# Reordering of the ScalarE and VectorE work at the start of the second feed-forward layer: first units, token sums and weight rounding

A Trainium2 kernel in raw Bass, reviewed for correctness before it was run.

## The reference

~~~python
import jax, jax.numpy as jnp
from jax import lax
import numpy as np
D_MODEL = 1024
BATCH = 1
SEQ = 512
DEPTH = 1
D_MIX = D_MODEL
GLA_WIDTH = D_MIX // 2
GLA_HEADS = 4
GLA_DV = GLA_WIDTH // GLA_HEADS
GLA_DK = GLA_DV // 2
GLA_KW = GLA_HEADS * GLA_DK
GLA_GATE_RANK = 16
GLA_TAU = 16.0
GLA_CHUNK = 64
ATT_WIDTH = D_MIX - GLA_WIDTH
ATT_HEADS = 8
ATT_HD = ATT_WIDTH // ATT_HEADS
ROT_DIM = ATT_HD // 4
ROPE_THETA = 500000.0
DILATED_PATTERNS = ((128, 1), (512, 4), (2048, 16))
ATT_BLOCK = 128
D_FF = 2816
EPS = 1e-6
IN_SIZES = (GLA_KW, GLA_KW, GLA_WIDTH, GLA_WIDTH, GLA_GATE_RANK, ATT_WIDTH, ATT_WIDTH, ATT_WIDTH)
D_IN = GLA_KW * 2 + GLA_WIDTH * 2 + GLA_GATE_RANK + ATT_WIDTH * 3
kernel_name = "hymba_gla_dilated_macaron_layer"
def rms_norm(x, g):
    xf = x.astype(jnp.float32)
    y = xf * lax.rsqrt(jnp.mean(xf * xf, axis=-1, keepdims=True) + EPS)
    return (y * g.astype(jnp.float32)).astype(x.dtype)
def swiglu(x, w1, w3, w2):
    return (jax.nn.silu(x @ w1) * (x @ w3)) @ w2
def rope_tables(positions):
    inv_freq = ROPE_THETA ** (-jnp.arange(0, ROT_DIM, 2, dtype=jnp.float32) / ROT_DIM)
    ang = positions.astype(jnp.float32)[..., None] * inv_freq
    return jnp.cos(ang)[:, :, None, :], jnp.sin(ang)[:, :, None, :]
def rope_partial(t, cos, sin):
    half = ROT_DIM // 2
    cos = cos.astype(t.dtype)
    sin = sin.astype(t.dtype)
    t1 = t[..., :half]
    t2 = t[..., half:ROT_DIM]
    return jnp.concatenate([t1 * cos - t2 * sin, t2 * cos + t1 * sin, t[..., ROT_DIM:]], axis=-1)
def gla_chunked(q, k, v, log_a):
    B, H, S, dk = q.shape
    dv = v.shape[-1]
    n = S // GLA_CHUNK
    def chunks(t):
        return t.astype(jnp.float32).reshape(B, H, n, GLA_CHUNK, t.shape[-1])
    q, k, v, g = chunks(q), chunks(k), chunks(v), chunks(log_a)
    b = jnp.cumsum(g, axis=3)
    b_last = b[:, :, :, -1:, :]
    q_dec = q * jnp.exp(b)
    k_inv = k * jnp.exp(-b)
    k_tail = k * jnp.exp(b_last - b)
    causal = jnp.tril(jnp.ones((GLA_CHUNK, GLA_CHUNK), dtype=bool))
    a = jnp.where(causal, jnp.einsum('bhnid,bhnjd->bhnij', q_dec, k_inv), 0.0)
    o_intra = jnp.einsum('bhnij,bhnje->bhnie', a, v)
    u = jnp.einsum('bhnjd,bhnje->bhnde', k_tail, v)
    decay = jnp.exp(b_last[:, :, :, 0, :])
    def step(state, inp):
        dec_c, u_c = inp
        return dec_c[..., None] * state + u_c, state
    init = jnp.zeros((B, H, dk, dv), jnp.float32)
    _, s_prev = lax.scan(step, init, (jnp.moveaxis(decay, 2, 0), jnp.moveaxis(u, 2, 0)))
    s_prev = jnp.moveaxis(s_prev, 0, 2)
    o_inter = jnp.einsum('bhnid,bhnde->bhnie', q_dec, s_prev)
    return (o_intra + o_inter).reshape(B, H, S, dv)
def dilated_branch(q, k, v, window, dilation):
    B, H, S, hd = q.shape
    L = S // dilation
    span = window // dilation
    nb = -(-L // ATT_BLOCK)
    Lp = nb * ATT_BLOCK
    def to_blocks(t):
        t = t.reshape(B, H, L, dilation, hd).transpose(0, 1, 3, 2, 4)
        t = jnp.pad(t, ((0, 0), (0, 0), (0, 0), (0, Lp - L), (0, 0)))
        return t.reshape(B, H, dilation, nb, ATT_BLOCK, hd)
    qb, kb, vb = to_blocks(q), to_blocks(k), to_blocks(v)
    shift = ((0, 0), (0, 0), (0, 0), (1, 0), (0, 0), (0, 0))
    kk = jnp.concatenate([jnp.pad(kb[:, :, :, :-1], shift), kb], axis=4)
    vv = jnp.concatenate([jnp.pad(vb[:, :, :, :-1], shift), vb], axis=4)
    s = jnp.einsum('bhrnqd,bhrnkd->bhrnqk', qb, kk).astype(jnp.float32)
    blk = jnp.arange(nb)[:, None, None]
    qi = jnp.arange(ATT_BLOCK)[None, :, None] + ATT_BLOCK
    ki = jnp.arange(2 * ATT_BLOCK)[None, None, :]
    dist = qi - ki
    mask = (dist >= 0) & (dist <= span) & (blk * ATT_BLOCK + ki - ATT_BLOCK >= 0)
    s = jnp.where(mask, s, -jnp.inf)
    m = jnp.max(s, axis=-1, keepdims=True)
    p = jnp.exp(s - m)
    den = jnp.sum(p, axis=-1, keepdims=True)
    o = jnp.einsum('bhrnqk,bhrnkd->bhrnqd', p.astype(v.dtype), vv).astype(jnp.float32) / den
    lse = (m + jnp.log(den))[..., 0]
    o = o.reshape(B, H, dilation, Lp, hd)[:, :, :, :L].transpose(0, 1, 3, 2, 4).reshape(B, H, S, hd)
    lse = lse.reshape(B, H, dilation, Lp)[:, :, :, :L].transpose(0, 1, 3, 2).reshape(B, H, S)
    return o, lse
def dilated_attention(q, k, v):
    outs, lses = [], []
    for window, dilation in DILATED_PATTERNS:
        o, lse = dilated_branch(q, k, v, window, dilation)
        outs.append(o)
        lses.append(lse)
    w = jax.nn.softmax(jnp.stack(lses, axis=0), axis=0)
    return jnp.sum(w[..., None] * jnp.stack(outs, axis=0), axis=0)
def setup_inputs(seed: int = 0) -> dict:
    key = jax.random.key(seed)
    ks = jax.random.split(key, 20)
    f32 = jnp.float32
    def nrm(k, shape, fan_in):
        return jax.random.normal(k, shape, f32) * (fan_in ** -0.5)
    def gain(k, shape):
        return 1.0 + 0.02 * jax.random.normal(k, shape, f32)
    x = jax.random.normal(ks[0], (BATCH, SEQ, D_MODEL), f32)
    positions = jnp.broadcast_to(jnp.arange(SEQ, dtype=jnp.int32)[None, :], (BATCH, SEQ))
    return {
        "x": x,
        "positions": positions,
        "ffn1_norm": gain(ks[1], (DEPTH, D_MODEL)),
        "ffn1_w1": nrm(ks[2], (DEPTH, D_MODEL, D_FF), D_MODEL),
        "ffn1_w3": nrm(ks[3], (DEPTH, D_MODEL, D_FF), D_MODEL),
        "ffn1_w2": nrm(ks[4], (DEPTH, D_FF, D_MODEL), D_FF),
        "mix_norm": gain(ks[5], (DEPTH, D_MODEL)),
        "w_in": nrm(ks[6], (DEPTH, D_MODEL, D_IN), D_MODEL),
        "gla_w_a2": nrm(ks[7], (DEPTH, GLA_GATE_RANK, GLA_KW), GLA_GATE_RANK),
        "gla_b_a": 0.01 * jax.random.normal(ks[8], (DEPTH, GLA_KW), f32),
        "gla_out_norm": gain(ks[9], (DEPTH, GLA_WIDTH)),
        "att_out_norm": gain(ks[10], (DEPTH, ATT_WIDTH)),
        "w_out": nrm(ks[11], (DEPTH, D_MIX, D_MODEL), D_MIX),
        "ffn2_norm": gain(ks[12], (DEPTH, D_MODEL)),
        "ffn2_w1": nrm(ks[13], (DEPTH, D_MODEL, D_FF), D_MODEL),
        "ffn2_w3": nrm(ks[14], (DEPTH, D_MODEL, D_FF), D_MODEL),
        "ffn2_w2": nrm(ks[15], (DEPTH, D_FF, D_MODEL), D_FF),
        "final_norm": gain(ks[16], (D_MODEL,)),
    }
def reference(x, positions, ffn1_norm, ffn1_w1, ffn1_w3, ffn1_w2, mix_norm, w_in, gla_w_a2, gla_b_a,
              gla_out_norm, att_out_norm, w_out, ffn2_norm, ffn2_w1, ffn2_w3, ffn2_w2, final_norm):
    B, S, _ = x.shape
    cos, sin = rope_tables(positions)
    offsets = []
    acc = 0
    for size in IN_SIZES[:-1]:
        acc += size
        offsets.append(acc)
    for l in range(DEPTH):
        x = x + 0.5 * swiglu(rms_norm(x, ffn1_norm[l]), ffn1_w1[l], ffn1_w3[l], ffn1_w2[l])
        h = rms_norm(x, mix_norm[l])
        proj = h @ w_in[l]
        gq, gk, gv, gr, ga, aq, ak, av = jnp.split(proj, offsets, axis=-1)
        def heads(t, nh):
            return t.reshape(B, S, nh, -1).transpose(0, 2, 1, 3)
        log_a = jax.nn.log_sigmoid((ga @ gla_w_a2[l] + gla_b_a[l]).astype(jnp.float32)) / GLA_TAU
        o_gla = gla_chunked(heads(gq, GLA_HEADS) * (GLA_DK ** -0.5), heads(gk, GLA_HEADS),
                            heads(gv, GLA_HEADS), heads(log_a, GLA_HEADS))
        o_gla = rms_norm(o_gla, gla_out_norm[l].reshape(GLA_HEADS, 1, GLA_DV))
        o_gla = o_gla.transpose(0, 2, 1, 3).reshape(B, S, GLA_WIDTH).astype(x.dtype) * jax.nn.silu(gr)
        q = rope_partial(aq.reshape(B, S, ATT_HEADS, ATT_HD), cos, sin) * (ATT_HD ** -0.5)
        k = rope_partial(ak.reshape(B, S, ATT_HEADS, ATT_HD), cos, sin)
        v = av.reshape(B, S, ATT_HEADS, ATT_HD)
        o_att = dilated_attention(q.transpose(0, 2, 1, 3), k.transpose(0, 2, 1, 3), v.transpose(0, 2, 1, 3))
        o_att = o_att.transpose(0, 2, 1, 3).reshape(B, S, ATT_WIDTH)
        o_att = rms_norm(o_att, att_out_norm[l]).astype(x.dtype)
        x = x + jnp.concatenate([o_gla, o_att], axis=-1) @ w_out[l]
        x = x + 0.5 * swiglu(rms_norm(x, ffn2_norm[l]), ffn2_w1[l], ffn2_w3[l], ffn2_w2[l])
    return rms_norm(x, final_norm)
_drawn_inputs = setup_inputs
def setup_inputs(seed=0):
    import zlib
    import numpy as np
    out = dict(_drawn_inputs(seed))
    spreads = {}
    factors = {'ffn1_norm': 4.655,
     'gla_b_a': 25.91,
     'gla_out_norm': 156.916,
     'att_out_norm': 87.273,
     'ffn2_norm': 25.359,
     'final_norm': 23.348}
    for name, (base, spread) in spreads.items():
        noise = np.random.default_rng([zlib.crc32(name.encode()), seed]).standard_normal(out[name].shape)
        drawn = base * np.exp(spread * noise) if base else spread * noise
        out[name] = __import__('jax').numpy.asarray(drawn.astype(out[name].dtype))
    for name, factor in factors.items():
        out[name] = (out[name] * factor).astype(out[name].dtype)
    return out
~~~

## The kernel before

This version passed the check below.

Parts that the change does not touch are left out, as marked.

~~~python
import math
from contextlib import ExitStack
import numpy as np
import concourse.bass as bass
from concourse import mybir
F32 = mybir.dt.float32
F32R = mybir.dt.float32r
I32 = mybir.dt.int32
U32 = mybir.dt.uint32
ALU = mybir.AluOpType
ACT = mybir.ActivationFunctionType
P = 128
D = 1024
S = 512
KC = D // P
ST = S // P
D_FF = 2816
FT = D_FF // P
PARTS = ((0, 12), (12, 22))
GLA_W, GLA_H, GLA_DV, GLA_DK, GLA_KW, GLA_RANK, CHUNK = 512, 4, 128, 64, 256, 16, 64
ATT_W, ATT_H, HD, ROT = 512, 8, 64, 16
NCH = S // CHUNK
EPS = 1e-6
THETA = 500000.0
PATTERNS = ((128, 1), (512, 4), (2048, 16))
GQ, GK, GV, GR, GA, AQ, AK, AV = 0, 256, 512, 1024, 1536, 1552, 2064, 2576
T_GQ, T_GK, T_GR, T_AQ, T_AK, T_GA = 0, 2, 4, 8, 9, 16
UP_W, A_W, V_W = 2 * D, 2 * D, 4 * S
FFN_UNITS = FT + 2 * KC
FFN_TILES = 2 * FT + 2 * KC
MIX_UNITS = 4 + 2 + 2 + 4 + 4
GA_COLS = 32
MIX_TILES = 1 + 16 + 8 + 8
BANK_CREDIT = 4
LAST_KC = PARTS[1][1] - PARTS[1][0]
LAST_UNITS, STAIR = LAST_KC // 2, 4
WARM = 9
FIRST_SQUARES = 3
SEVEN = {(0, 0): (5, 6, 7, 8, 9, 10, 11), (0, 12): tuple(range(10)), (2, 0): tuple(range(3, 12)),
         (2, 12): tuple(range(10))}
TOKEN_SUMS = {0: {1: (1,), 2: (2, 3)}, 2: {0: (2, 3)}}
PAIRS = KC // 2
QUAD = 4 * P
B22_AT, B21_AT, B11_AT, B12_AT = 0, QUAD, 2 * QUAD, 3 * QUAD
UP_AT = {(0, 0): B11_AT, (0, 1): B12_AT, (1, 0): B21_AT, (1, 1): B22_AT}
G_FFN1, G_MIX, G_FFN2, G_FINAL, G_GLA, G_ATT, G_BA = 0, 8, 16, 24, 32, 36, 40
N_GAINS = 42
C_ID, C_ONE, C_FREQ, C_SGN, C_EPS = 0, 128, 256, 257, 258
N_CONST = 259
M_STRIP, M_TRI, M_SCAN = 0, 512, 1024
N_MASKS = 1536
ATT_TILES = ((0, 1), (2,), (3,))
PER_PAIR = len(ATT_TILES)
ATT_STEPS = PER_PAIR * ATT_H // 2
HALF = S // 2
PROB_BUFS = 3
MOVES = 16
MOVES_BEFORE = {2: range(0, 5), 3: range(5, 11), 4: range(11, MOVES)}
SHARED_FROM = 8
NORM = {0: 0, 2: 2}
OUT_BANKS = (0, 1, 4, 5, 2, 3, 6, 7)
OUT_GROUP = 4
TILE_STEPS = (0, 1, 2, 4, 5, 7)
HEAD_STEPS = (0, 0, 1, 1, 2, 3, 4, 4, 5, 6)
PART_STEPS = (7, 8, 10, 11, 12, 13, 13, 14)
MAGIC = 1.5 * 2.0 ** 23
TWO_PI = (6.28125, 0.00193500518798828125, 2 * math.pi - 6.28125 - 0.00193500518798828125)
SCORE_SCALE = HD ** -0.5
FAR = -1e30
def layer_program(nc, xw_dram, positions, gains_in, up1, down1, w_proj, w_ga, w_v, w_a2, w_o, up2, down2,
                  const_in, masks_in, final_gain, out):
    ctx = ExitStack()
    with ctx:
        def sb(name, shape, dt=F32, scope=ctx):
            return scope.enter_context(nc.sbuf_tensor(name, shape, dt))
        def sem(name):
            return ctx.enter_context(nc.semaphore(name))
# ... lines 78 to 180 left out
        ps = [ctx.enter_context(nc.psum_tensor(f"bank{b}", [P, S], F32)) for b in range(8)]
# ... lines 182 to 313 left out
        U_LAST = 2 * FFN_UNITS + MIX_UNITS - KC
        N_UNITS = U_LAST + LAST_UNITS
        T_LAST = 2 * FFN_TILES + MIX_TILES - KC
# ... lines 317 to 335 left out
        def in_tokens(layer, kind, a):
            return layer == 2 and kind == "down" and a > 0
        def ffn_phases(u0, t0):
            out = []
            for a, b in PARTS:
# ... lines 341 to 382 left out
        def _(sp):
# ... lines 384 to 413 left out
            ffn(0, up1, down1)
            sp.wait_ge(tile_out, BANK_CREDIT + FFN_TILES - KC)
            sp.dma_start(masks[:], masks_in).then_inc(masks_landed, 16)
            sp.dma_start(raw_ga[:].rearrange("p k c -> p (k c)"), w_ga).then_inc(ga_in, 16)
# ... lines 418 to 433 left out
        def _(pool):
# ... lines 435 to 443 left out
            step(nc.gpsimd.tensor_scalar(ang[:], ang[:], const[:, C_FREQ:C_FREQ + 1], None, ALU.mult))
            pool.wait_ge(tile_out, BANK_CREDIT + 2 * PARTS[0][1])
            for table, quarter in ((rope_s, 0.0), (rope_c, 0.25)):
                step(nc.gpsimd.tensor_scalar(turn, ang[:], 1 / (2 * math.pi), quarter, ALU.mult, ALU.add))
# ... lines 448 to 464 left out
        def _(act):
            def split(u, i, size):
                act.wait_ge(w_in[u % 2], 16 * (u // 2 + 1) + 16 * i)
                nc.scalar.activation(w_hi[slot_of(u)][:, 0:size], raw[u % 2][:, 0:size], ACT.Copy).then_inc(w_round, 1)
            def round_raw(u, side):
                act.wait_ge(w_in[u % 2], 16 * (u // 2 + 1))
                hi = w_hi[(first_half[u] + side) % 2]
# ... lines 472 to 474 left out
                else:
                    nc.scalar.activation(hi[:, 0:QUAD], raw[u % 2][:, B22_AT:B22_AT + QUAD], ACT.Copy)
            def round_sums(u, side):
                act.wait_ge(w_sums, 4 * sevens.index(u) + 4)
                hi = w_hi[(first_half[u] + side) % 2]
# ... lines 480 to 489 left out
            def split_next(u, i, tiles):
                if isinstance(i, int):
                    u, i = u + 2 * i, 0
                    if split_count(u) + 1 < len(halves):
                        act.wait_ge(tile_done, tiles)
                        round_half(split_count(u) + 1)
                else:
                    act.wait_ge(tile_done, tiles)
                    split(u + 2, i, unit_size(u + 2))
            def round_h(layer, m, col):
# ... lines 500 to 514 left out
            def move_blocks(n):
# ... lines 516 to 521 left out
                ).then_inc(x_moved, 16)
            def scale_pair(layer, p):
                done, gain = PAIRS * (layer // 2) + p, G_FFN2 if layer else G_FFN1
                if p:
# ... lines 526 to 532 left out
                ins.then_inc(h_scaled, 1)
            def round_pair(layer, p):
                act.wait_ge(sums_step, 3 * (PAIRS * (layer // 2) + p) + 3)
                nc.scalar.activation(tok_sums[1 + layer // 2][:, p, 0, :, :], spare(4, 8), ACT.Copy).then_inc(sums_round, 1)
            def ffn(layer, base, tbase, g_hi, gate, prod, next_gain):
                gb = FT * (layer // 2)
                for kind, u0, t0, n, a in ffn_phases(base, tbase):
                    def silu(f):
                        if u0 + f in sevens:
                            act.wait_ge(gate_scaled, sevens.index(u0 + f) + 1)
                        else:
                            act.wait_ge(tile_out, BANK_CREDIT + t0 + 2 * f + 1)
                        nc.scalar.activation(gate[:], gate[:], ACT.Silu).then_inc(silu_done, 1)
                    def round_g(f):
                        if u0 + f in sevens:
                            act.wait_ge(up_half, 2 * sevens.index(u0 + f) + 2)
                        act.wait_ge(tile_out, BANK_CREDIT + t0 + 2 * f + 2)
                        nc.scalar.activation(g_hi[:, f, :], prod[:], ACT.Copy).then_inc(g_round, 1)
                    def snap(f, term):
                        s, bank = sevens.index(u0 + f), 2 * (f % 2)
                        act.wait_ge(term_done, 4 * s + term + 1)
                        if term == 0 and s >= 2:
                            act.wait_ge(gate_scaled, s - 1)
                        if term == 0 and layer == 0 and a:
                            act.wait_ge(ang_sin, 2)
                        if term == 1 and s:
                            act.wait_ge(up_half, 2 * s - 1)
                        where = (ps[bank + 1][:, 0:HALF], ps[bank][:, HALF:S], ps[bank + 1][:, 0:HALF],
                                 ps[bank + 1][:, 0:HALF])[term]
                        to = (snap_gate[s % 2][:, 0:HALF], snap_up[:, 0:HALF], snap_gate[s % 2][:, HALF:S],
                              snap_up[:, HALF:S])[term]
                        nc.scalar.activation(to, where, ACT.Copy).then_inc(snap_taken, 1)
                    def up_phase():
                        made = TOKEN_SUMS[layer] if a == 0 else {}
                        for f in range(n + 1):
                            seven = f < n and u0 + f in sevens
                            pairs, coming = made.get(f - 1, ()), made.get(f, ())
                            if u0 == 0 and f == 2:
                                silu(0)
                                split_next(1, 0, t0 + 4)
                                round_pair(0, 0)
                                round_g(0)
                            elif u0 == 0 and f == 1:
                                scale_pair(0, coming[0])
                                continue
                            turning = seven and f and u0 + f - 1 not in sevens
                            if f:
                                if not turning and (u0 + f - 1 not in sevens or f == n):
                                    silu(f - 1)
                                if f == n:
                                    round_g(f - 1)
                                if not (u0 == 0 and f == 2):
                                    split_next(u0 + f - 1, 0, t0 + 2 * f)
                            if seven:
                                snap(f, 0)
                            if turning or f and u0 + f - 1 in sevens and f < n:
                                silu(f - 1)
                            if seven:
                                snap(f, 1)
# ... lines 592 to 612 left out
                    def down(i, j):
                        m = 2 * i + j
                        if a:
                            act.wait_ge(tile_out, BANK_CREDIT + t0 + m + 1)
                            if layer == 0:
                                round_h(1, m, next_gain)
                            square_x(layer + 1, m)
                            if layer == 0 and isinstance(i, int) and m == KC - 1:
                                round_squares(1)
                        split_next(u0 + j, i, t0 + m + 1)
                    if in_tokens(layer, kind, a):
                        continue
                    if kind == "up":
                        if a == 0:
                            n_sum = NORM[layer]
                            round_squares(n_sum)
                            if layer:
                                split_next(u0 - 1, 0, t0)
                                round_pair(layer, 0)
                                scale_pair(layer, 1)
                            else:
                                scale_pair(0, 0)
                            act.wait_ge(sums_done, n_sum + 1)
                            nc.scalar.activation(rstd[:], ps[6][:], ACT.Ln, bias=const[:, C_EPS:C_EPS + 1],
                                                 scale=1.0 / D).then_inc(sums_out, 1)
                            act.wait_ge(sums_out, n_sum + 1)
                            nc.scalar.activation(rstd[:], rstd[:], ACT.Exp, scale=-0.5).then_inc(rstd_done, 1)
                            if layer:
                                round_pair(layer, 1)
                        up_phase()
                        continue
                    with act.Fori(0, n // 2 - 1) as i:
                        for j in range(2):
                            down(i, j)
                    for j in range(2):
                        if j and layer == 0 and a:
                            nc.scalar.activation(wa2_hi[:], wa2[:], ACT.Copy).then_inc(wa2_round, 1)
                        down(n // 2 - 1, j)
            act.dma_start(gains[:].rearrange("p n a -> p (n a)"), gains_in).then_inc(gains_in_sem, 16)
            for m in range(KC):
                act.wait_ge(xw_in[m] if m < KC - 1 else w_in[0], 16)
                nc.scalar.activation(w_hi[0][:, first_cols(m)], x[:, m, S:S + 2 * P],
                                     ACT.Copy).then_inc(first_round if m < KC - 1 else w_round, 1)
                if m == 0:
                    act.wait_ge(gains_in_sem, 16)
                round_h(0, m, G_FFN1)
            def square_first(m):
                nc.scalar.activation(first_squares[m], x[:, m, 0:S], ACT.Square).then_inc(first_sq, 1)
            for m in range(FIRST_SQUARES):
                square_first(m)
            split(1, 0, unit_size(1))
            for m in range(FIRST_SQUARES, KC):
                square_first(m)
            split_next(0, 0, 2)
# ... lines 667 to 671 left out
            nc.scalar.activation(rope_c[:], rope_c[:], ACT.Sin).then_inc(rope_tab, 1)
            act.wait_ge(tile_done, T_MIX + 2)
            nc.scalar.activation(gate_in[:, 0, :], ps[4][:], ACT.Copy).then_inc(gate_round, 1)
            root(1)
            U, T = U_MIX - 1, T_MIX
# ... lines 677 to 700 left out
            for n in range(4):
                act.wait_ge(tile_out, BANK_CREDIT + T + 9)
                nc.scalar.activation(projT[:, T_GR + n, :], projT[:, T_GR + n, :], ACT.Silu).then_inc(gr_done, 1)
            act.wait_ge(v_half, 1)
# ... lines 705 to 714 left out
            def move_tile(n, w):
                t = T + 17 + 2 * n + w
                act.wait_ge(tile_done, t + 1)
                act.wait_ge(tile_out, BANK_CREDIT + t)
                nc.scalar.activation(projT[:, T_AQ + 2 * n + w, :], ps[w][:], ACT.Copy).then_inc(tile_out, 1)
            def square_gla(g):
# ... lines 721 to 742 left out
            def round_quarter(u, q, tiles):
                cols = slice(q * S, q * S + S)
                if q == 0:
                    act.wait_ge(tile_done, tiles)
                    act.wait_ge(w_in[u % 2], 16 * (u // 2 + 1))
                nc.scalar.activation(w_hi[slot_of(u)][:, cols], raw[u % 2][:, cols],
# ... lines 749 to 805 left out
            UO, TO = U + 13, T + 25
# ... lines 807 to 817 left out
            for m in range(6):
                if m == OUT_GROUP - 1:
                    split_next(UO + 2, 0, TO + OUT_GROUP)
                act.wait_ge(tile_out, BANK_CREDIT + TO + m + 1)
                round_h(2, m, G_FFN2)
                square_x(2, m)
            scale_pair(2, 0)
            act.wait_ge(tile_out, BANK_CREDIT + TO + 7)
            square_x(2, 6)
            act.wait_ge(h_free, 1)
            round_h(2, 6, G_FFN2)
            act.wait_ge(tile_out, BANK_CREDIT + TO + 8)
            round_h(2, 7, G_FFN2)
            square_x(2, 7)
# ... lines 832 to 862 left out
        def _(dve):
# ... lines 864 to 938 left out
            def reciprocal_root(root, n, out):
                dve.wait_ge(root_done, root)
                nc.vector.reciprocal(out, out).then_inc(rstd_done, 1)
                dve.wait_ge(rstd_done, n + 1)
            def sum_pair(layer, p):
                made = 3 * (PAIRS * (layer // 2) + p)
                dve.wait_ge(h_scaled, PAIRS * (layer // 2) + p + 1)
                if p:
                    dve.wait_ge(sums_ready, made // 3)
                b12 = spare(1, 2)
                nc.vector.tensor_tensor(spare(4, 7, 2), spare(0, 4, 3), b12.broadcast_to([P, 2, HALF]),
                                        ALU.subtract).then_inc(sums_step, 1)
                dve.wait_ge(sums_step, made + 1)
                nc.vector.scalar_tensor_tensor(spare(5, 6), spare(4, 5), -1.0, spare(3, 4),
                                               ALU.mult, ALU.subtract).then_inc(sums_step, 1)
                dve.wait_ge(sums_step, made + 2)
                nc.vector.scalar_tensor_tensor(spare(7, 8), spare(5, 6), -1.0, spare(2, 3),
                                               ALU.mult, ALU.subtract).then_inc(sums_step, 1)
            def low_pair(layer, p):
                sums = tok_sums[1 + layer // 2]
                dve.wait_ge(sums_round, PAIRS * (layer // 2) + p + 1)
                nc.vector.tensor_tensor(sums[:, p, 1, :, :], spare(4, 8), sums[:, p, 0, :, :].bitcast(F32),
                                        ALU.subtract).then_inc(sums_ready, 1)
            def ffn(layer, base, tbase, g_hi, g_lo, gate, prod, next_gain):
                gb = FT * (layer // 2)
                for kind, u0, t0, n, a in ffn_phases(base, tbase):
                    if in_tokens(layer, kind, a):
                        continue
                    def gate_of_eight(f):
                        t, bank = t0 + 2 * f, 4 if u0 + f == 0 else 2 * (f % 2)
                        dve.wait_ge(tile_done, t + 1)
                        nc.vector.tensor_tensor(gate[:], ps[bank][:], rstd[:], ALU.mult).then_inc(tile_out, 1)
                    def product_of_eight(f):
                        t, bank = t0 + 2 * f, 4 if u0 + f == 0 else 2 * (f % 2)
                        dve.wait_ge(tile_done, t + 2)
                        dve.wait_ge(silu_done, gb + a + f + 1)
                        nc.vector.tensor_tensor(prod[:], ps[bank + 1][:], gate[:], ALU.mult).then_inc(tile_out, 1)
                    def gate_of_seven(f):
                        s, t, bank = sevens.index(u0 + f), t0 + 2 * f, 2 * (f % 2)
                        dve.wait_ge(tile_done, t + 1)
                        dve.wait_ge(snap_taken, 4 * s + 3)
                        nc.vector.tensor_tensor(gate[:], ps[bank][:], snap_gate[s % 2], ALU.add).then_inc(tile_out, 1)
                        dve.wait_ge(tile_out, BANK_CREDIT + t + 1)
                        nc.vector.tensor_tensor(gate[:], gate[:], rstd[:], ALU.mult).then_inc(gate_scaled, 1)
                        dve.wait_ge(snap_taken, 4 * s + 4)
                        nc.vector.tensor_tensor(prod[:, HALF:S], snap_up[:, 0:HALF], snap_up[:, HALF:S],
                                                ALU.add).then_inc(up_half, 1)
                    def product_of_seven(f):
                        s, t, bank = sevens.index(u0 + f), t0 + 2 * f, 2 * (f % 2)
                        dve.wait_ge(silu_done, gb + a + f + 1)
                        dve.wait_ge(up_half, 2 * s + 1)
                        nc.vector.scalar_tensor_tensor(prod[:, HALF:S], prod[:, HALF:S], -1.0, gate[:, HALF:S],
                                                       ALU.mult, ALU.mult).then_inc(up_half, 1)
                        dve.wait_ge(tile_done, t + 2)
                        nc.vector.scalar_tensor_tensor(prod[:, 0:HALF], ps[bank + 1][:, 0:HALF], -1.0, gate[:, 0:HALF],
                                                       ALU.mult, ALU.mult).then_inc(tile_out, 1)
                    def low_g(f):
                        dve.wait_ge(g_round, gb + a + f + 1)
                        nc.vector.tensor_tensor(g_lo[:, f, :], prod[:], g_hi[:, f, :].bitcast(F32),
                                                ALU.subtract).then_inc(g_ready, 1)
                        dve.wait_ge(g_ready, gb + a + f + 1)
                    def up_phase():
                        made = TOKEN_SUMS[layer] if a == 0 else {}
                        for f in range(n + 1):
                            seven = f < n and u0 + f in sevens
                            pairs = made.get(f - 1, ())
                            summed = False
                            if f:
                                if u0 + f - 1 in sevens:
                                    gate_of_seven(f - 1)
                                    if f < n:
                                        split_next(u0 + f - 1, 0)
                                    product_of_seven(f - 1)
                                else:
                                    gate_of_eight(f - 1)
                                    if layer and a == 0 and f == 1:
                                        low_pair(layer, 1)
                                    if pairs:
                                        sum_pair(layer, pairs[0])
                                    product_of_eight(f - 1)
                                    if u0 + f - 1 == 0:
                                        split_next(1, 0)
                                    elif u0 + f - 1 != 1:
                                        split_next(u0 + f - 1, 0)
                                if u0 == 0 and f == PARTS[0][1] - 3:
                                    dve.wait_ge(pool_step, 2)
                                if u0 + f == 1:
                                    low_pair(0, 0)
                                if pairs:
                                    low_pair(layer, pairs[0])
                                if seven:
                                    v, side = halves[first_half[u0 + f] + 2]
                                    summed = v in sevens and side == 0
                                    if summed:
                                        add_blocks(v)
                                low_g(f - 1)
                                if f == n:
                                    split_next(u0 + f - 1, 0)
                                for p in pairs[1:]:
                                    sum_pair(layer, p)
                                    low_pair(layer, p)
# ... lines 1040 to 1045 left out
                    def down(i, j):
                        m = 2 * i + j
                        dve.wait_ge(tile_done, t0 + m + 1)
                        dve.wait_ge(tile_out, BANK_CREDIT + t0 + m)
                        nc.vector.tensor_tensor(prod[:], ps[4 + j][:], rstd[:], ALU.mult).then_inc(down_scaled, 1)
                        dve.wait_ge(down_scaled, scaled_before + m + 1)
                        nc.vector.scalar_tensor_tensor(x[:, m, 0:S], prod[:], 0.5, x[:, m, 0:S],
                                                       ALU.mult, ALU.add).then_inc(tile_out, 1)
                        if a:
                            if layer == 0:
                                low_h(8 + m, m, next_gain)
                            add_square(layer + 1, m)
                            if layer == 0 and isinstance(i, int) and m == KC - 1:
                                low_squares(1)
                        split_next(u0 + j, i)
                    scaled_before = KC * layer + (KC if a else 0)
                    if kind == "up":
                        if a == 0:
                            if layer:
                                low_squares(NORM[layer])
                            sum_pair(layer, 0)
                            if layer:
                                split_next(u0 - 1, 0)
                                low_pair(layer, 0)
                                sum_pair(layer, 1)
                            dve.wait_ge(rstd_done, NORM[layer] + 1)
                            clear_sums()
                        up_phase()
                        continue
                    with dve.Fori(0, n // 2 - 1) as i:
                        for j in range(2):
                            down(i, j)
                    for j in range(2):
                        if j and layer == 0 and a:
                            dve.wait_ge(ga_in, 16)
                            nc.vector.tensor_tensor(w_gate[:], raw_ga[:],
                                                    gains[:, G_MIX:G_MIX + KC, :].broadcast_to([P, KC, GA_COLS]),
                                                    ALU.mult).then_inc(ga_scaled, 1)
                            dve.wait_ge(wa2_round, 1)
                            nc.vector.tensor_tensor(wa2_lo[:], wa2[:], wa2_hi[:].bitcast(F32),
                                                    ALU.subtract).then_inc(wa2_split, 1)
                        down(n // 2 - 1, j)
            nc.vector.memset(credit[:], 0.0).then_inc(tile_out, BANK_CREDIT)
            nc.vector.memset(rope_c[:, 0:P], 0.0).then_inc(warm_zero, 1)
            for m in range(KC):
                if m < KC - 1:
                    dve.wait_ge(first_round, m + 1)
                else:
                    dve.wait_ge(w_round, 1)
                nc.vector.tensor_tensor(w_lo[0][:, first_cols(m)], x[:, m, S:S + 2 * P],
                                        w_hi[0][:, first_cols(m)].bitcast(F32),
                                        ALU.subtract).then_inc(first_split if m < KC - 1 else w_split, 1)
# ... lines 1098 to 1118 left out
            U, T = U_MIX - 1, T_MIX
            def query_tile(w, t):
                dve.wait_ge(tile_done, t + 1)
                nc.vector.tensor_tensor(projT[:, T_GQ + w, :], ps[w][:], rstd[:], ALU.mult).then_inc(tile_out, 1)
            query_tile(0, T)
# ... lines 1124 to 1126 left out
            def project(unit, tile, t):
                for w in range(2):
                    dve.wait_ge(tile_done, t + w + 1)
                    nc.vector.tensor_tensor(projT[:, tile + w, :], ps[2 * ((unit + 1) % 2) + w][:], rstd[:],
                                            ALU.mult).then_inc(tile_out, 1)
            def values_out(values, banks, t0):
                dve.wait_ge(tok_diag, 1)
                for t in range(ST):
                    dve.wait_ge(tile_done, t0 + t + 1)
                    nc.vector.tensor_scalar(values[:, t, :], ps[banks[t]][:], rstd_tok[:, t:t + 1], None,
                                            ALU.mult).then_inc(tile_out, 1)
            def rotate(n):
                t = T_AQ + n
                dve.wait_ge(tile_out, BANK_CREDIT + T + 17 + n + 1)
                if n == 0:
                    dve.wait_ge(et_done, 2)
# ... lines 1143 to 1266 left out
            def add_tokens(t, half):
                cols = slice(half * S, half * S + S)
                dve.wait_ge(tile_done, T_LAST + 2 * t + half + 1)
                dve.wait_ge(x_moved, 16 * MOVES)
                nc.vector.scalar_tensor_tensor(x_tok[:, t, cols], last_bank(t, half)[:], rstd_tok[:, t:t + 1], x_tok[:, t, cols],
# ... lines 1272 to 1358 left out
            for t in range(ST):
                dve.wait_ge(tile_done, T + 13 + t + 1)
                nc.vector.tensor_scalar(x[:, 2 * t:2 * t + 2, S:S + 2 * P],
                                        ps[(2, 3, 0, 1)[t]][:].rearrange("p (a f) -> p a f", a=2),
# ... lines 1363 to 1403 left out
            UO, TO = U + 13, T + 25
# ... lines 1405 to 1413 left out
            for m in range(KC):
                if m == KC - 1:
                    low_h(16 + 6, 6, G_FFN2)
                dve.wait_ge(tile_done, TO + m + 1)
                nc.vector.tensor_tensor(x[:, m, 0:S], x[:, m, 0:S], ps[OUT_BANKS[m]][:], ALU.add).then_inc(tile_out, 1)
                if m == OUT_GROUP - 1:
# ... lines 1420 to 1422 left out
                if m:
                    add_square(2, m - 1)
            dve.wait_ge(tile_out, BANK_CREDIT + TO + KC)
            low_h(16 + KC - 1, KC - 1, G_FFN2)
            add_square(2, KC - 1)
# ... lines 1428 to 1437 left out
        def _(pe):
# ... lines 1439 to 1442 left out
            def tile_of(slot, w, bank, order=range(KC), wait=None, base=0, hidden_g=None, col_of=proj_col):
                m_hi, m_lo = hidden_g or (h_hi, h_lo)
                for pos, k in enumerate(order):
# ... lines 1446 to 1448 left out
                    last = product(ps[bank][:], w_hi[slot][:, col:col + P], w_lo[slot][:, col:col + P],
                                   m_hi[:, k, :], m_lo[:, k, :], pos == 0, pos == len(order) - 1)
                last.then_inc(tile_done, 1)
            def channel_sums(n, bank):
                pe.wait_ge(ones_rounded, 1)
# ... lines 1454 to 1457 left out
            def ffn(layer, base, tbase, g_hi, g_lo, gate, prod):
                gb, sums = FT * (layer // 2), tok_sums[1 + layer // 2]
                for kind, u0, t0, n, a in ffn_phases(base, tbase):
                    if in_tokens(layer, kind, a):
                        continue
                    def eight(f):
                        first = layer and a == 0 and f == 0
                        pe.wait_ge(w_split, split_count(u0 + f))
                        for w in range(2):
                            t = t0 + 2 * f + w
                            if not u0 + f == 2:
                                pe.wait_ge(tile_out, t + BANK_CREDIT - 3)
                            tile_of(slot_of(u0 + f), w, 2 * (f % 2) + w, wait=h_ready if first and w == 0 else None,
                                    base=8 * layer, col_of=up_col)
                            if first and w == 1:
                                pe.wait_ge(sq_added, 9 * layer)
                                pe.wait_ge(tile_out, BANK_CREDIT + t0)
                                channel_sums(NORM[layer], 6)
                    def seven(f):
# ... lines 1477 to 1494 left out
                        pe.wait_ge(w_part, s + 1)
                        pe.wait_ge(tile_out, t + BANK_CREDIT - 2)
                        pe.wait_ge(sums_ready, PAIRS * (layer // 2 + 1))
                        term(ups[:, left], 0, 0, block(0, left), start=True).then_inc(term_done, 1)
# ... lines 1499 to 1506 left out
                        term(ups[:, left], 1, QUAD, summed(2)).then_inc(term_done, 1)
                        term(gates[:, right], 1, 2 * QUAD, block(1, right)).then_inc(tile_done, 1)
                        pe.wait_ge(snap_taken, 4 * s + 4)
                        term(ups[:, left], 1, 0, summed(3)).then_inc(tile_done, 1)
                    def first_unit():
                        def weights_ready(k, own, whole):
# ... lines 1513 to 1516 left out
                        for k in range(KC):
# ... lines 1518 to 1525 left out
                            for w in range(2):
# ... lines 1527 to 1531 left out
                                if k == KC - 1:
                                    last.then_inc(tile_done, 1)
                    def late_low(slot, w, bank, rounded, split):
                        rounded()
# ... lines 1536 to 1542 left out
                        for k in range(KC):
                            col = up_col(w, k)
                            last = nc.tensor.matmul(ps[bank][:], w_lo[slot][:, col:col + P], h_hi[:, k, :],
                                                    start=False, stop=k == KC - 1)
                        last.then_inc(tile_done, 1)
                    def second_unit():
                        late_low(1, 0, 2, lambda: pe.wait_ge(w_round, 2), lambda: pe.wait_ge(w_split, 2))
                        for k in range(KC):
# ... lines 1551 to 1553 left out
                            if k == KC // 2 - 1:
                                channel_sums(0, 6)
                        last.then_inc(tile_done, 1)
                    def down(i, j, first=False):
                        t = t0 + 2 * i + j
                        pe.wait_ge(w_split, first_half[u0 + j] + 1 + 2 * i)
                        pe.wait_ge(tile_out, t + BANK_CREDIT - 1)
                        tile_of(slot_of(u0 + j), 0, 4 + j, order=range(parts[a]), wait=g_ready if first else None,
                                base=gb + a, hidden_g=(g_hi, g_lo))
# ... lines 1563 to 1579 left out
            pe.wait_ge(w_split, split_count(U_MIX))
            pe.wait_ge(tile_out, BANK_CREDIT + T_MIX - 1)
            tile_of(slot_of(U_MIX), 0, 0, wait=h_ready, base=8)
            pe.wait_ge(ga_scaled, 1)
            for k in range(KC):
                g = k % 4
                last = nc.tensor.matmul(ps[4][GA_COLS * g:GA_COLS * (g + 1), :], w_gate[:, k, :], x[:, k, 0:S],
                                        start=k < 4, stop=k >= 4)
            last.then_inc(tile_done, 1)
            pe.wait_ge(sq_added, 9)
            channel_sums(1, 6)
            U, T = U_MIX - 1, T_MIX
            tile_of(slot_of(U_MIX), 1, 1)
            def project(unit, t, n_before):
                pe.wait_ge(w_split, split_count(U + unit))
                pe.wait_ge(tile_out, BANK_CREDIT + n_before + 1)
                for w in range(2):
                    tile_of(slot_of(U + unit), w, 2 * ((unit + 1) % 2) + w)
            def project_values(unit, half, banks, free):
                slot = slot_of(U + unit)
                pe.wait_ge(w_split, split_count(U + unit))
                for t in range(ST):
# ... lines 1602 to 1609 left out
                    if half:
                        last.then_inc(tile_done, 1)
                if half == 0:
                    last.then_inc(v_half, 1)
# ... lines 1614 to 1777 left out
            UO, TO = U + 13, T + 25
# ... lines 1779 to 1875 left out
def _constants():
# ... lines 1877 to 1885 left out
    masks[:, M_TRI:M_TRI + S] = np.tile(tri, (1, ST))
# ... lines 1887 to 1896 left out
def kernel(x, positions, ffn1_norm, ffn1_w1, ffn1_w3, ffn1_w2, mix_norm, w_in, gla_w_a2, gla_b_a, gla_out_norm,
# ... lines 1898 to 1923 left out
    arrays = {
# ... lines 1925 to 1934 left out
        "w_a2": np.tile(np.pad(np.asarray(gla_w_a2)[0], ((0, GA_COLS - GLA_RANK), (0, 0))), (P // GA_COLS, 1)),
# ... lines 1936 to 1942 left out
    ap = {k: nc.dram_tensor("in_" + k, v.shape, mybir.dt.from_np(v.dtype), kind="ExternalInput").ap() for k, v in arrays.items()}
    out = nc.dram_tensor("out", (ST, P, D), F32, kind="ExternalOutput").ap()
# ... lines 1945 to 1950 left out
~~~

## The change

The second feed-forward layer begins with three ordinary units while the token sums for the seven-product units are still being made. The change takes the first three trips out of the shared `up_phase` loop and writes their ScalarE and VectorE work by hand, so that the loop for that phase starts at `SECOND_FROM = 3`. Unit 2's weights are rounded and split first, the second gate is evacuated before `low_g(0)`, and pairs 2 and 3 of the token sums fill the gaps. The arithmetic and the tile order stay as they were, and layer 0 keeps its `TOKEN_SUMS` schedule.

~~~diff
--- before.py
+++ after.py
@@ -37,9 +37,10 @@
 WARM = 9
 FIRST_SQUARES = 3
 SEVEN = {(0, 0): (5, 6, 7, 8, 9, 10, 11), (0, 12): tuple(range(10)), (2, 0): tuple(range(3, 12)),
          (2, 12): tuple(range(10))}
-TOKEN_SUMS = {0: {1: (1,), 2: (2, 3)}, 2: {0: (2, 3)}}
+TOKEN_SUMS = {1: (1,), 2: (2, 3)}
+SECOND_FROM = 3
 PAIRS = KC // 2
 QUAD = 4 * P
 B22_AT, B21_AT, B11_AT, B12_AT = 0, QUAD, 2 * QUAD, 3 * QUAD
 UP_AT = {(0, 0): B11_AT, (0, 1): B12_AT, (1, 0): B21_AT, (1, 1): B22_AT}
@@ -562,10 +563,10 @@
                         to = (snap_gate[s % 2][:, 0:HALF], snap_up[:, 0:HALF], snap_gate[s % 2][:, HALF:S],
                               snap_up[:, HALF:S])[term]
                         nc.scalar.activation(to, where, ACT.Copy).then_inc(snap_taken, 1)
                     def up_phase():
-                        made = TOKEN_SUMS[layer] if a == 0 else {}
-                        for f in range(n + 1):
+                        made = TOKEN_SUMS if layer == a == 0 else {}
+                        for f in range(SECOND_FROM if layer and a == 0 else 0, n + 1):
                             seven = f < n and u0 + f in sevens
                             pairs, coming = made.get(f - 1, ()), made.get(f, ())
                             if u0 == 0 and f == 2:
                                 silu(0)
@@ -637,9 +638,21 @@
                                                  scale=1.0 / D).then_inc(sums_out, 1)
                             act.wait_ge(sums_out, n_sum + 1)
                             nc.scalar.activation(rstd[:], rstd[:], ACT.Exp, scale=-0.5).then_inc(rstd_done, 1)
                             if layer:
+                                split_next(u0, 0, t0 + 2)
                                 round_pair(layer, 1)
+                                scale_pair(layer, 2)
+                                silu(0)
+                                round_pair(layer, 2)
+                                round_g(0)
+                                scale_pair(layer, 3)
+                                silu(1)
+                                round_pair(layer, 3)
+                                act.wait_ge(tile_done, t0 + 4)
+                                round_raw(u0 + 3, 0)
+                                round_g(1)
+                                round_sums(u0 + 3, 0)
                         up_phase()
                         continue
                     with act.Fori(0, n // 2 - 1) as i:
                         for j in range(2):
@@ -997,10 +1010,10 @@
                         nc.vector.tensor_tensor(g_lo[:, f, :], prod[:], g_hi[:, f, :].bitcast(F32),
                                                 ALU.subtract).then_inc(g_ready, 1)
                         dve.wait_ge(g_ready, gb + a + f + 1)
                     def up_phase():
-                        made = TOKEN_SUMS[layer] if a == 0 else {}
-                        for f in range(n + 1):
+                        made = TOKEN_SUMS if layer == a == 0 else {}
+                        for f in range(SECOND_FROM if layer and a == 0 else 0, n + 1):
                             seven = f < n and u0 + f in sevens
                             pairs = made.get(f - 1, ())
                             summed = False
                             if f:
@@ -1010,10 +1023,8 @@
                                         split_next(u0 + f - 1, 0)
                                     product_of_seven(f - 1)
                                 else:
                                     gate_of_eight(f - 1)
-                                    if layer and a == 0 and f == 1:
-                                        low_pair(layer, 1)
                                     if pairs:
                                         sum_pair(layer, pairs[0])
                                     product_of_eight(f - 1)
                                     if u0 + f - 1 == 0:
@@ -1069,8 +1080,23 @@
                                 low_pair(layer, 0)
                                 sum_pair(layer, 1)
                             dve.wait_ge(rstd_done, NORM[layer] + 1)
                             clear_sums()
+                            if layer:
+                                gate_of_eight(0)
+                                split_next(u0, 0)
+                                low_pair(layer, 1)
+                                sum_pair(layer, 2)
+                                product_of_eight(0)
+                                dve.wait_ge(tile_out, BANK_CREDIT + t0 + 2)
+                                gate_of_eight(1)
+                                low_pair(layer, 2)
+                                low_g(0)
+                                sum_pair(layer, 3)
+                                product_of_eight(1)
+                                low_pair(layer, 3)
+                                split_next(u0 + 1, 0)
+                                low_g(1)
                         up_phase()
                         continue
                     with dve.Fori(0, n // 2 - 1) as i:
                         for j in range(2):
~~~

## The check

The check is the build for the chip, then a run in the instruction-level simulator with its race detector on. The run must end, and the outputs must be finite and agree with the reference within bounds. The ways it can end:

A. it passes
B. a data race: two accesses to the same memory (SBUF, PSUM or DRAM) that nothing orders, a PSUM bank conflict among them
C. a semaphore race: a wait that different increments can meet, or an increment or clear that is not ordered with a wait and can change what the wait sees
D. deadlock or hang: instructions wait on each other for ever, whether the build finds the cycle, the simulator stops, or the run times out
E. NaN or inf turns up in an output or on the way
F. wrong values: finite, but they differ from the reference by more than the check allows
G. a read of memory that was never written or still holds another tile's data, or an access out of bounds
H. the build refuses the kernel: no space, an operand or instruction that the hardware rules do not allow, or a check of the builder such as low-precision accumulation
I. the chip stops the program with an error

## The review, before the run

**Coverage.** For layer 2 with `a == 0`, the old trips f=0..2 did silu/round_g/low_g for units 0 and 1, `split_next(u0)`, `split_next(u0+1)` and pairs 2 and 3.
- The new blocks contain each of these once. `low_pair(layer, 1)` moved out of the loop with them.
- Trip 3 still handles unit 2 and its `split_next(u0 + 2, ...)`.
- The second part (`a == 12`) still starts at 0. The 16 `x_moved` moves need x after the first down phase, so they should sit there and not be skipped.
- Layer 0 gets the same dictionary as before.

**Deadlock, ACT against DVE.**
- ACT's `split_next(u0, 0, t0 + 2)` waits for tile t0+2. PE finishes that tile before `channel_sums`, which ACT has already awaited.
- DVE `sum_pair(2,2)` needs `h_scaled` 7, from `scale_pair(layer, 2)`, which comes before `silu(0)`.
- `product_of_eight(0)` needs `silu(0)`, which needs only `gate_of_eight(0)`, earlier on DVE.
- ACT `round_pair(2)` needs `sums_step` 21, and `low_pair(2)` needs `sums_round` 7.
- `round_g(0)` needs product 0. `sum_pair(3)` needs `h_scaled` 8 and `sums_ready` 7.
- `silu(1)` needs gate 1. `round_pair(3)` needs `sums_step` 24, issued before `product_of_eight(1)`.
- ACT's `round_g(1)` precedes `round_sums(u0 + 3, 0)`. DVE issues product 1 before `split_next(u0 + 1, 0)`, where the block sums should be made, then awaits g_round in `low_g(1)`. No cycle.

**Counts.** `tile_out` still rises as gate 0, product 0, gate 1, product 1.
- PE's eight(2) on banks 0 and 1 waits for t0+5 and t0+6, so gate 0 and product 0 have been read.
- seven(3) on banks 2 and 3 waits for `t + BANK_CREDIT - 2` = t0+8, so product 1 has been read.
- `sums_ready` reaches 8 before seven(3) starts. Halves are rounded in the old order: u0+2, then side 0 of u0+3.

**gate.** `gate_of_eight(1)` now precedes `low_g(0)`, whose waits used to order it behind product 0. The new `dve.wait_ge(tile_out, BANK_CREDIT + t0 + 2)` restores this. It is needed: no other wait orders gate 1's overwrite behind product 0's read of `gate`. The Trainium skill (VectorE: DVE Perf Modes) warns that the pipeline drain does not make a same-engine read-after-write safe without a wait; it does not speak of an overwrite after a read. `silu(1)` waits for t0+3. Gate 2 follows `low_g(1)`, which depends on product 1.

**prod.** Product 1 writes after `low_g(0)`, which awaits both ACT's rounding and its own `g_ready`.

**spare.** `scale_pair(2)` follows ACT's wait for `sums_step` 18, and `scale_pair(3)` the wait for 21. `sum_pair(p)` waits for `sums_ready` of the pair before, so blocks 4..7 are free.

**Weight slots.** ACT overwrites u0's slot after tile t0+2 and u0+1's slot after tile t0+4. DVE follows through the rounding semaphore, so w_lo is ordered by the same chain.

**Numerics.** The operations and operands are unchanged. No new shape or dtype appears.

**Least trusted place.** This is `low_pair(layer, 3)` followed directly by `split_next(u0 + 1, 0)` on DVE. Formerly gate 1 and product 1, with a wait on `silu(1)`, stood between them. If the weight block sums share storage with `spare(4, 8)` and `add_blocks` does not wait for `low_pair(layer, 3)`, that is an unguarded write after read. The buffer definitions and `add_blocks` are not shown. No visible line makes the two share. A second, smaller doubt is whether `round_half` is exactly `round_raw` plus `round_sums`. The helper names and matching arguments say so.

A 0.69, B 0.14, C 0.03, D 0.07, E 0.01, F 0.03, G 0.01, H 0.01, I 0.01.

Forecast: A

## The result

The version passed the check.

## An earlier try

An earlier version of this change failed with a data race:

~~~text
RaceCondition: Single-core race (core 0)
WRITE(gate2) without proper synchronization with prior op READ(gate2) which is DVE instruction #642, but this WRITE is only synchronized with DVE instructions through #640.
Prior Instruction I-3471 : DVE TensorTensor wait:S[silu_done]>=23 out=[dt.float32@prod2_set:[[512, 128], [1, 512]]] in=[dt.float32@bank1_set:[[512, 128], [1, 512]], dt.float32@gate2_set:[[512, 128], [1, 512]]] op=AluOpType.mult  update:S[tile_out]++1
Current Instruction I-3473 : DVE TensorTensor wait:S[tile_done]>=96 out=[dt.float32@gate2_set:[[512, 128], [1, 512]]] in=[dt.float32@bank2_set:[[512, 128], [1, 512]], dt.float32@rstd_set:[[512, 128], [1, 512]]] op=AluOpType.mult  update:S[tile_out]++1
~~~

From that version to this one:

~~~diff
--- before.py
+++ after.py
@@ -1081,18 +1081,19 @@
                                 sum_pair(layer, 1)
                             dve.wait_ge(rstd_done, NORM[layer] + 1)
                             clear_sums()
                             if layer:
                                 gate_of_eight(0)
                                 split_next(u0, 0)
                                 low_pair(layer, 1)
                                 sum_pair(layer, 2)
                                 product_of_eight(0)
+                                dve.wait_ge(tile_out, BANK_CREDIT + t0 + 2)
                                 gate_of_eight(1)
                                 low_pair(layer, 2)
                                 low_g(0)
                                 sum_pair(layer, 3)
                                 product_of_eight(1)
                                 low_pair(layer, 3)
                                 split_next(u0 + 1, 0)
                                 low_g(1)
                         up_phase()
~~~

## Which parts matter

Each of these was run through the same check:

- the change without its part at lines 641 to 642 (from `round_pair(layer, 1)`) of the kernel before: deadlocked ("DeadlockException: Deadlock detected! / simulate(): machine quiescent with 7 timeline(s) still parked — deadlock: /   core 0 I-10235: parked on SemWait { wait: SyncWait { sync_type: semaphore, id: 96, ant_name: Some("barrier_Pool_Activation_PE_DVE_SP_gather"), wait_mode: sem_ge_imm, wait_value: Some(4), wait_reg: None }, receive_overhead_ns: 8 }")
- the change without its part at lines 1073 to 1073 (from `up_phase()`) of the kernel before: deadlocked ("DeadlockException: Deadlock detected! / simulate(): machine quiescent with 13 timeline(s) still parked — deadlock: /   core 0 I-10209: parked on SemWait { wait: SyncWait { sync_type: semaphore, id: 96, ant_name: Some("barrier_Pool_Activation_PE_DVE_SP_gather"), wait_mode: sem_ge_imm, wait_value: Some(4), wait_reg: None }, receive_overhead_ns: 8 }")

## Why

**The gate buffer decides it.** There is one `gate` per layer, and `product_of_eight(0)` reads it. The reordering puts `gate_of_eight(1)`, which overwrites it, ahead of `low_g(0)`.

In the loop order, `low_g(0)` stood between them. It waits for `g_round`, and ACT's `round_g(0)` raises that only after `tile_out` shows product 0.

The earlier try dropped that chain without a replacement. Its race names a read that waits for `silu_done` >= 23, and gb + a + f + 1 = 22 + 0 + 0 + 1, so this is product 0. The write waits for `tile_done` >= 96. With t0 = 60 + 33 = 93, that is t0 + 2 + 1, so it is gate 1.

The wait on tile 95 could not help. PE's unit 1 asks for no `tile_out` value beyond 97, which is reached before gate 0.

The added line is `dve.wait_ge(tile_out, BANK_CREDIT + t0 + 2)`, that is 99: 4 credits, 93 earlier tiles, gate 0 and product 0. A value of 98 would count only gate 0 and leave the read open; not run.

**`silu` in place.** `silu(1)` waits for 4 + 93 + 3 = 100, which only gate 1 supplies. `product_of_eight(1)` waits for `silu_done` 24.

**`prod`.** Product 1 follows `low_g(0)`. That call awaits ACT's rounding through `g_round` and its own read of `prod` through `dve.wait_ge(g_ready, gb + a + f + 1)`. Swapping the two would reopen a hazard on `prod`; not run.

**Token sums.** `sum_pair(layer, 2)` waits for `h_scaled` 7 and `sums_ready` 6, and `sum_pair(layer, 3)` for 8 and 7. `round_pair` waits for `sums_step` 21 and 24. ACT raises the `h_scaled` values and DVE the `sums_step` values earlier on their paths; the `sums_ready` values come from DVE's own earlier `low_pair` calls. PE's `seven(3)` waits for `sums_ready` 8, which `low_pair(layer, 3)` gives.

**PSUM.** PE's unit 2 waits for `tile_out` 98 and 99 before it writes banks 0 and 1. Unit 3 waits for 101 before banks 2 and 3.

**The halves need each other.** Two runs each drop one engine's inserted code while the loops still start at 3. Both deadlock.

- Without the DVE code, DVE goes from `clear_sums()` to `gate_of_eight(2)`, which waits for `tile_done` 98. PE has finished units 0 and 1 (97) and stands at unit 2. That unit asks for `w_split` and then `tile_out` 98. DVE's next `tile_out` increment lies behind its own wait, so each waits for the other.
- Without the ACT code, ACT reaches the trip-3 `split_next`, which waits for `tile_done` 99. DVE can get no further than `sum_pair(layer, 2)`, which waits for `h_scaled` 7. ACT's program now raises it only to 6, since pairs 2 and 3 of layer 2 are also gone from `TOKEN_SUMS`. The increment is missing altogether.

**Not settled.** The deadlock text as printed names only a parked barrier, so the first stuck wait in each run is reasoned from code. It could come earlier, inside helpers such as `split_next` whose DVE body is left out. The storage behind `add_blocks` and the trips that call `move_blocks` are also left out; only the pass speaks for them. No timing is shown, so any gain in speed is unproven.

## On a chip

The pass shows ordering and values in the simulator for one set of inputs; nothing shown reports a run or a timing on a chip. The skill page on VectorE measures stale same-engine reads after writes without a wait, but not an overwrite after a read as in the earlier try, so how the chip would have treated that order is open.

## The review in hindsight

The forecast was right, and the step that decided it was the `gate` paragraph. It saw that `gate_of_eight(1)` now precedes `low_g(0)`, "whose waits used to order it behind product 0", and that the new wait on `tile_out` restores the order. The earlier try failed with exactly that race, so the line was correctly called needed.

The "Least trusted place", `low_pair(layer, 3)` before `split_next(u0 + 1, 0)`, was the review's main stated doubt and, if real, would have been a data race. The pass with the race detector on showed no such conflict.

One real flaw is in the counts. PE's waits are given as raw semaphore values ("t0+5 and t0+6", "t0+8"), while "`silu(1)` waits for t0+3" leaves out `BANK_CREDIT`. The raw value there is t0+7. Read side by side, the numbers suggest `silu(1)` needs less than unit 2 does, when it needs more: 100 against 98 and 99. The conclusions do not depend on it.

## What to carry to other kernels

When a reordering moves an overwrite of a single buffer ahead of a later step, check whether that step's waits were what ordered the overwrite after the last read; program order on the same engine did not satisfy the race detector here. Put back a wait whose value counts the reading instruction itself, and work the number out with credits included. When trips are taken out of a loop that several engines walk, check that each engine's replacement supplies every increment the others wait for: leaving out either engine's part here deadlocked.
